# A change to a kernel

A Trainium2 kernel in raw Bass. Each change is traced through the code before it is run; then its result is given, and at the end why.

## The inputs

From the reference program:

~~~python
D_MODEL = 1024
BATCH = 1
SEQ = 256
DEPTH = 2
HEAD_DIM = 64
SB_HEADS = D_MODEL // 256
SB_WIDTH = SB_HEADS * HEAD_DIM
CV_WIDTH = D_MODEL // 4
CV_KERNEL = 31
DL_HEADS = D_MODEL // 128
DL_WIDTH = DL_HEADS * HEAD_DIM
MIX_WIDTH = SB_WIDTH + CV_WIDTH + DL_WIDTH
IN_WIDTH = 3 * SB_WIDTH + 2 * CV_WIDTH + 3 * DL_WIDTH
DL_PATTERN = ((128, 1), (512, 4), (2048, 16))
BLOCK = 128
ROPE_THETA = 10000.0
N_MEM = 256
X_HEADS = 4
X_HEAD_DIM = D_MODEL // X_HEADS
D_FF = 2816
FFN_KERNEL = 3
EPS = 1e-6
kernel_name = 'hybrid_stickbreak_conformer_dilated'
_drawn_inputs = setup_inputs
def setup_inputs(seed: int = 0) -> dict:
    key = jax.random.key(seed)
    ks = jax.random.split(key, 32)
    f32 = jnp.float32
    def dense(k, shape, fan_in):
        return jax.random.normal(k, shape, f32) * (fan_in ** -0.5)
    def gain(k, shape):
        return 1.0 + 0.02 * jax.random.normal(k, shape, f32)
    def bias(k, shape):
        return 0.02 * jax.random.normal(k, shape, f32)
    offset = jax.random.randint(ks[2], (BATCH, 1), 0, 1024, dtype=jnp.int32)
    positions = (offset + jnp.arange(SEQ, dtype=jnp.int32)[None, :]).astype(jnp.int32)
    return {
        'x': jax.random.normal(ks[0], (BATCH, SEQ, D_MODEL), f32),
        'mem': jax.random.normal(ks[1], (BATCH, N_MEM, D_MODEL), f32),
        'positions': positions,
        'mix_norm_pre': gain(ks[3], (DEPTH, D_MODEL)),
        'w_in': dense(ks[4], (DEPTH, D_MODEL, IN_WIDTH), D_MODEL),
        'cv_w': dense(ks[5], (DEPTH, CV_KERNEL, CV_WIDTH), CV_KERNEL),
        'cv_b': bias(ks[6], (DEPTH, CV_WIDTH)),
        'cv_ln_g': gain(ks[7], (DEPTH, CV_WIDTH)),
        'cv_ln_b': bias(ks[8], (DEPTH, CV_WIDTH)),
        'cv_pw_w': dense(ks[9], (DEPTH, CV_WIDTH, CV_WIDTH), CV_WIDTH),
        'cv_pw_b': bias(ks[10], (DEPTH, CV_WIDTH)),
        'w_out': dense(ks[11], (DEPTH, MIX_WIDTH, D_MODEL), MIX_WIDTH),
        'mix_norm_post': gain(ks[12], (DEPTH, D_MODEL)),
        'x_norm_pre': gain(ks[13], (DEPTH, D_MODEL)),
        'mem_norm': gain(ks[14], (DEPTH, D_MODEL)),
        'x_wq': dense(ks[15], (DEPTH, D_MODEL, D_MODEL), D_MODEL),
        'x_wk': dense(ks[16], (DEPTH, D_MODEL, D_MODEL), D_MODEL),
        'x_wv': dense(ks[17], (DEPTH, D_MODEL, D_MODEL), D_MODEL),
        'x_wo': dense(ks[18], (DEPTH, D_MODEL, D_MODEL), D_MODEL),
        'x_norm_post': gain(ks[19], (DEPTH, D_MODEL)),
        'ffn_norm_pre': gain(ks[20], (DEPTH, D_MODEL)),
        'ffn_w_up': dense(ks[21], (DEPTH, D_MODEL, 2 * D_FF), D_MODEL),
        'ffn_conv_w': dense(ks[22], (DEPTH, FFN_KERNEL, 2 * D_FF), FFN_KERNEL),
        'ffn_conv_b': bias(ks[23], (DEPTH, 2 * D_FF)),
        'ffn_w_down': dense(ks[24], (DEPTH, D_FF, D_MODEL), D_FF),
        'ffn_norm_post': gain(ks[25], (DEPTH, D_MODEL)),
    }
def setup_inputs(seed=0):
    import zlib
    import numpy as np
    out = dict(_drawn_inputs(seed))
    spreads = {}
    factors = {'cv_ln_g': 3.689,
     'cv_ln_b': 4.655,
     'mix_norm_post': 2.884,
     'x_norm_pre': 3.329,
     'x_norm_post': 3.29,
     'ffn_norm_pre': 2.988,
     'ffn_conv_b': 2.858,
     'ffn_norm_post': 4.114,
     'cv_pw_b': 2.975}
    for name, (base, spread) in spreads.items():
        noise = np.random.default_rng([zlib.crc32(name.encode()), seed]).standard_normal(out[name].shape)
        drawn = base * np.exp(spread * noise) if base else spread * noise
        out[name] = jnp.asarray(drawn.astype(out[name].dtype))
    for name, factor in factors.items():
        out[name] = (out[name] * factor).astype(out[name].dtype)
    return out
~~~

## The kernel

This version passes the check below. Parts that the changes do not touch are left out, as marked.

~~~python
from contextlib import ExitStack
import numpy as np
import concourse.bass as bass
from concourse import mybir
F32 = mybir.dt.float32
F32R = mybir.dt.float32r
BF16 = mybir.dt.bfloat16
I32 = mybir.dt.int32
ACT = mybir.ActivationFunctionType
ALU = mybir.AluOpType
AX_X = mybir.AxisListType.X
P = 128
DEPTH = 2
D = 1024
SEQ = 256
TOK = SEQ // P
KC = D // P
HD = 64
SB_W, CV_W, DL_W = 256, 256, 512
DL_HEADS = DL_W // HD
CV_K = 31
D_FF = 2816
# ... lines 23 to 25 left out
NT = 512
HALF = HD // 2
UNITS = 2
GW = UNITS * NT
PER_TILE = KC // UNITS
UP_TILES = 2 * D_FF // NT
# ... lines 32 to 40 left out
G_XO = G_XQ + 2 * PER_TILE
G_UP = G_XO + 2 * PER_TILE
G_DOWN = G_UP + UP_TILES * PER_TILE
GROUPS = G_DOWN + 2 * DOWN_GROUPS
RING = 4
AHEAD = RING - 1
HELD = 4
def held(g):
    return G_XO <= g < G_XO + HELD or G_UP <= g < G_UP + HELD
def load_order(g):
    u = g % GROUPS - G_UP
    return g if not 0 <= u < 2 * HELD else g + (HELD if u < HELD else -HELD)
def used_before(g):
    return g + 1 - (RING + HELD if G_XO <= g < G_UP + 2 * HELD + RING else RING)
# ... lines 55 to 75 left out
        self.engine, self.sem, self.n = engine, sem, 0
# ... lines 77 to 83 left out
    def __init__(self, sem, per_layer, before=0, unit=1):
        self.sem, self.per_layer, self.before, self.unit = sem, per_layer, before, unit
    def at(self, layer, n):
        return (layer * self.per_layer + (self.before + n)) * self.unit
def hybrid_trunk(nc, x, mem, pos, consts, gains, params, pw, stream, out):
    with ExitStack() as ctx:
        def sb(name, cols, dt=F32):
            return ctx.enter_context(nc.sbuf_tensor(name, [P, cols], dt))
        def signal(name, per_layer, before=0, unit=1):
            return Signal(ctx.enter_context(nc.semaphore(name)), per_layer, before, unit)
# ... lines 94 to 96 left out
        arena = sb("arena", ARENA)
        gT = nc.alloc_sbuf_tensor_at("gT", [P, 2 * FFC * SEQ], F32R, offset=base)
        assert 2 * g_bytes <= ARENA * 4
        gT_tile = lambda j, part: gT[:, (2 * j + part) * 2 * SEQ:(2 * j + part + 1) * 2 * SEQ]
        held_at = 14 * 1024
        held_hi = nc.alloc_sbuf_tensor_at("held_hi", [P, HELD * GW], F32R, offset=base + held_at)
        held_lo = nc.alloc_sbuf_tensor_at("held_lo", [P, HELD * GW], F32R, offset=base + held_at + HELD * GW * 4)
        assert held_at + 2 * HELD * GW * 4 <= ARENA * 4
        raw = sb("raw", RING * GW)
        whi = sb("whi", RING * GW, F32R)
# ... lines 107 to 114 stand in the diff
        mT_lo = sb("mT_lo", KC * SEQ, F32R)
        memn = sb("memn", TOK * D)
        KT = sb("KT", KC * SEQ)
        V = sb("V", TOK * D)
        gpre = sb("gpre", D)
        gpost = sb("gpost", D)
        par = sb("par", PC)
        pww = sb("pww", 2 * CV_W)
        cst = sb("cst", CC)
        trig = sb("trig", TOK * 2 * HALF)
        stat = sb("stat", 96)
        posi = sb("posi", TOK, I32)
        junk = sb("junk", TOK * D, BF16)
# ... lines 128 to 138 left out
        qr, kr = sb_a[:, 0:TOK * NT], sb_a[:, TOK * NT:2 * TOK * NT]
        ra, rb = sb_a[:, 2 * TOK * NT:2 * TOK * NT + NT], sb_a[:, 2 * TOK * NT + NT:2 * TOK * NT + 2 * NT]
        dqT = part(4 * SEQ).rearrange("p (c n) -> p c n", c=4)
        dkT = part(4 * SEQ).rearrange("p (c n) -> p c n", c=4)
        dlv = part(TOK * NT)
# ... lines 144 to 146 left out
        sms = [[sm0[:, 0:AW], sm0[:, AW:2 * AW]], [V[:, NT:NT + AW], V[:, D + NT:D + NT + AW]]]
        pT = part(2 * AW).rearrange("p (h n) -> p h n", h=2)
        sb_w = [a.rearrange("p c n -> p (c n)")[:, 0:2 * AW] for a in (dqT, dkT)]
        rows = [xn[:, 0:TOK * NT], xn[:, TOK * NT:2 * TOK * NT]]
        taken[0] = 0
        qT = part(KC * SEQ).rearrange("p (c n) -> p c n", c=KC)
        xp = part(2 * TOK * SEQ).rearrange("p (b t n) -> p b t n", b=2, t=TOK)
        xpT = part(2 * SEQ)
        assert taken[0] * 4 <= held_at
        def home(g):
            hi, lo = (held_hi, held_lo) if held(g) else (whi, wlo)
            s = slice(g % RING * GW, (g % RING + 1) * GW)
# ... lines 159 to 174 stand in the diff
        tri = cst[:, CC_TRI:CC_TRI + P]
        ones = cst[:, CC_ONE:CC_ONE + P]
        sbmask = cst[:, CC_SB:CC_SB + 2 * AW]
        negm = cst[:, CC_NEG:CC_NEG + AW]
        mult = cst[:, CC_MUL:CC_MUL + AW]
        raw_in = [signal(f"raw_in{s}", GROUPS // RING, unit=16) for s in range(RING)]
        w_hi = signal("w_hi", GROUPS)
        w_lo = signal("w_lo", GROUPS)
        w_used = signal("w_used", GROUPS, before=RING)
# ... lines 184 to 253 left out
        mix_hi = signal("mix_hi", KC)
        mix_lo = signal("mix_lo", KC)
        rows_in = signal("rows_in", 3 * TOK)
        rows_tr = signal("rows_tr", TOK)
        qT_in = signal("qT_in", 2 + TOK)
        q_half = signal("q_half", 1)
        xs_done = signal("xs_done", X_HEADS)
        xnb = signal("xnb", X_HEADS)
        xe_done = signal("xe_done", X_HEADS)
        xp_ready = signal("xp_ready", X_HEADS)
        xp_tr = signal("xp_tr", X_HEADS)
        xpT_in = signal("xpT_in", X_HEADS)
        xo_done = signal("xo_done", X_HEADS)
# ... lines 267 to 272 stand in the diff
        gv_done = signal("gv_done", UP_TILES)
        g_hi = signal("g_hi", UP_TILES)
        g_lo = signal("g_lo", UP_TILES)
        half_set = signal("half_set", 0, before=1)
        dve_chain = ctx.enter_context(nc.semaphore("dve_chain"))
        act_chain = ctx.enter_context(nc.semaphore("act_chain"))
        out_done = signal("out_done", 0, before=TOK, unit=16)
        def st(i, n=1):
# ... lines 281 to 285 left out
        def chunks(buf, b, t):
            return buf[:, :].rearrange("p (c n) -> p c n", c=KC)[:, 4 * b:4 * b + 4, t * P:(t + 1) * P]
        def blocks(ps, n=4):
            return ps[:, 0:n * P].rearrange("p (c n) -> p c n", c=n)
        block = ctx.enter_context(nc.Block())
        @block.sync
        def _(sp_):
            tiles = lambda a: a.rearrange("(t p) n -> p t n", p=P)
            sp_.dma_start(cst[:, 0:CC_TRI], consts[:, 0:CC_TRI]).then_inc(head_in.sem, 16)
            sp_.dma_start(memn[:, 0:D], mem[0:P, :]).then_inc(mem0_in.sem, 16)
            sp_.dma_start(gpre[:, :], gains[0, MEM_G, :].partition_broadcast(P)).then_inc(mgain_in.sem, 16)
            sp_.dma_start(memn[:, D:2 * D], mem[P:2 * P, :]).then_inc(mem1_in.sem, 16)
            for s in range(2):
                sp_.dma_start(raw[:, s * GW:(s + 1) * GW], stream[s]).then_inc(raw_in[s].sem, 16)
            sp_.dma_start(h[:, :].rearrange("p (t n) -> p t n", t=TOK), tiles(x)).then_inc(x_in.sem, 16)
            for s in range(2, RING):
                sp_.dma_start(raw[:, s * GW:(s + 1) * GW], stream[s]).then_inc(raw_in[s].sem, 16)
            sp_.dma_start(cst[:, CC_TRI:CC], consts[:, CC_TRI:CC]).then_inc(cst_in.sem, 16)
            for g in range(RING, DEPTH * GROUPS):
                s = g % RING
                sp_.wait_ge(w_lo.sem, g + 1 - RING)
                sp_.dma_start(raw[:, s * GW:(s + 1) * GW], stream[load_order(g)]).then_inc(raw_in[s].sem, 16)
            for t in range(TOK):
                sp_.wait_ge(h_ready.sem, h_ready.at(DEPTH, 2 * (t + 1) - 2 * TOK))
                sp_.dma_start(out[t * P:(t + 1) * P, :], h[:, t * D:(t + 1) * D]).then_inc(out_done.sem, 16)
# ... lines 311 to 367 left out
        def _(act):
            own = Chain(act, act_chain)
            def memory_hi(l, t, n0=0):
                for b in range(2):
                    act.wait_ge(mt_tr.sem, mt_tr.at(l, n0 + 2 * t + b + 1))
                    act.activation(chunks(mT_hi, b, t), blocks(psCD[b]), ACT.Copy).then_inc(mt_hi.sem, 1)
            def split_group(l, g):
                s = g % RING
                act.wait_ge(raw_in[s].sem, raw_in[s].at(l, g // RING + 1))
                act.wait_ge(w_used.sem, w_used.at(l, used_before(g)))
                act.activation(home(g)[0], raw[:, s * GW:(s + 1) * GW], ACT.Copy).then_inc(w_hi.sem, 1)
# ... lines 379 to 398 left out
            for l in range(DEPTH):
                split_to = [RING]
                def split(upto):
                    upto = min(upto, GROUPS * (DEPTH - l) - 1)
                    for g in range(split_to[0], upto + 1):
                        split_group(l, g)
                    split_to[0] = max(split_to[0], upto + 1)
# ... lines 406 to 408 left out
                def squares_first(bank_set, g_end):
                    act.wait_ge(w_used.sem, w_used.at(l, g_end))
                    for t in range(TOK):
                        square_y(t, 0, bank_set)
                def turn(i, halves, g_end):
# ... lines 414 to 421 left out
                    for n, bank_set, _, g in halves:
                        act.wait_ge(w_used.sem, w_used.at(l, g))
# ... lines 424 to 431 left out
                def turn_to_up():
# ... lines 433 to 438 left out
                    act.wait_ge(w_used.sem, w_used.at(l, G_XO + 6))
# ... lines 440 to 442 left out
                    act.wait_ge(w_used.sem, w_used.at(l, G_XO + 2 * PER_TILE))
# ... lines 444 to 448 left out
                def input_hi(i, t):
                    for b in range(2):
                        act.wait_ge(xt_tr.sem, xt_tr.at(l, 2 * TOK * i + 2 * t + b + 1))
                        act.activation(chunks(xT_hi, b, t), blocks(psCD[b]), ACT.Copy).then_inc(xt_hi.sem, 1)
                def transposed_in(dst, src, g_end, arrived):
                    act.wait_ge(w_used.sem, w_used.at(l, g_end))
                    for b in range(2):
                        act.activation(dst[:, b * 2 * SEQ:(b + 1) * 2 * SEQ], src[b], ACT.Copy).then_inc(arrived.sem, 1)
                def v_rows(n, src, g_end):
                    act.wait_ge(w_used.sem, w_used.at(l, g_end))
                    for t in range(TOK):
                        act.activation(V[:, t * D + n * NT:t * D + (n + 1) * NT], src[t], ACT.Copy).then_inc(V_in.sem, 1)
# ... lines 461 to 475 left out
                def p_columns(c):
                    for r in range(2):
# ... lines 478 to 480 left out
                        act.activation(pT[:, r, :], psCD[r][:, 0:AW], ACT.Copy).then_inc(pT_in.sem, 1)
# ... lines 482 to 504 left out
                act.wait_ge(w_used.sem, w_used.at(l, G_CV + PER_TILE))
                def columns(dst, ready, arrived):
                    for t in range(TOK):
                        act.wait_ge(ready.sem, ready.at(l, t + 1))
                        act.activation(dst[:, :, t * P:(t + 1) * P], blocks(psCD[t]), ACT.Copy).then_inc(arrived.sem, 1)
                act.activation(sig, accs[1][1][:, :], ACT.Sigmoid).then_inc(cv_sig.sem, 1)
# ... lines 511 to 519 left out
                act.wait_ge(w_used.sem, w_used.at(l, G_DLV + PER_TILE))
                for t in range(TOK):
                    act.activation(dlv[:, t * NT:(t + 1) * NT], accs[1][t][:, :], ACT.Copy).then_inc(dlv_in.sem, 1)
# ... lines 523 to 544 left out
                act.wait_ge(w_used.sem, w_used.at(l, G_SBV + PER_TILE // 2))
                act.activation(sbv, accs[1][0][:, :], ACT.Copy).then_inc(sbv_in.sem, 1)
# ... lines 547 to 558 left out
                mixed_hi(1, sbo_done, 2, psAB[1][:, 0:SEQ])
                for c in range(2):
                    act.wait_ge(ln_tb.sem, ln_tb.at(l, c + 1))
                    act.activation(sil[:, c * SEQ:(c + 1) * SEQ], psCD[c][:, 0:SEQ], ACT.Silu,
                                   scale=par[:, PC_LNG + c:PC_LNG + c + 1],
                                   bias=par[:, PC_LNB + c:PC_LNB + c + 1]).then_inc(silu.sem, 1)
                v_rows(0, [accs[1][t][:, :] for t in range(TOK)], G_WV0 + PER_TILE)
                split(G_OUT + AHEAD)
                for c in range(2):
                    mixed_hi(2 + c, pw_done, c + 1, psCD[c][:, 0:SEQ], par[:, PC_PWB + c:PC_PWB + c + 1])
# ... lines 569 to 573 left out
                v_rows(1, psAB, G_WV1 + PER_TILE)
                split(G_XQ + PER_TILE - 1)
                input_hi(1, 1)
                def rows_out(bank_set, dst, g_end):
                    act.wait_ge(w_used.sem, w_used.at(l, g_end))
                    for t in range(TOK):
                        act.activation(dst[:, t * NT:(t + 1) * NT], accs[bank_set][t][:, :], ACT.Copy).then_inc(rows_in.sem, 1)
                def exp_head(hd):
# ... lines 582 to 584 left out
                    for t in range(TOK):
                        e = act.activation(xp[:, hd % 2, t, :], psAB[hd % 2][:, t * SEQ:(t + 1) * SEQ], ACT.Exp,
                                           bias=st(S_XNB + 2 * (hd % 2) + t), scale=(D // X_HEADS) ** -0.5,
                                           accum_out=st(S_XDEN + 2 * (hd % 2) + t))
                    e.then_inc(xe_done.sem, 1)
                def xp_columns(hd):
# ... lines 591 to 593 left out
                    act.activation(xpT, psCD[0][:, :], ACT.Copy).then_inc(xpT_in.sem, 1)
                def crossed_hi(hd):
                    act.wait_ge(xo_done.sem, xo_done.at(l, hd + 1))
                    act.activation(oT_hi[:, hd * 2 * SEQ:(hd + 1) * 2 * SEQ], psCD[1][:, :], ACT.Copy).then_inc(xo_hi.sem, 1)
# ... lines 598 to 600 left out
                for t in range(TOK):
                    act.wait_ge(rows_tr.sem, rows_tr.at(l, t + 1))
                    act.activation(qT[:, 0:4, t * P:(t + 1) * P], blocks(psCD[t]), ACT.Copy).then_inc(qT_in.sem, 1)
# ... lines 604 to 607 left out
                for b, (done, n) in enumerate(((q_half, 1), (w_used, G_XQ + 2 * PER_TILE))):
                    act.wait_ge(done.sem, done.at(l, n))
                    act.activation(qT[:, 4 + 2 * b:6 + 2 * b, :].rearrange("p c n -> p (c n)"), accs[1][b][:, :],
                                   ACT.Copy).then_inc(qT_in.sem, 1)
# ... lines 612 to 622 left out
                split(G_XO + 4 + AHEAD)
                crossed_hi(3)
                turn_to_up()
                split(G_UP + 2 * HELD + 2)
                rows_out(1, rows[0], G_UP + HELD)
                split(G_UP + 2 * HELD + 3)
                rows_out(0, rows[1], G_UP + 2 * HELD)
# ... lines 630 to 636 stand in the diff
                        act.wait_ge(gv_done.sem, gv_done.at(l, j - 1))
                    for c in range(4):
                        fc = (FFC if c >= 2 else 0) + 2 * j + c % 2
                        e = act.activation(y[:, c, :], up_chunk(j, c), ACT.Identity,
# ... lines 641 to 646 stand in the diff
                        act.wait_ge(g_lo.sem, g_lo.at(l, j - 1))
                    act.activation(ffg[j % 2].rearrange("p (c n) -> p c n", c=2), ffy[j % 2][:, 0:2, :],
                                   ACT.Gelu_apprx_tanh).then_inc(gelu_done.sem, 1)
                def gate_hi(j):
                    act.wait_ge(gv_done.sem, gv_done.at(l, j + 1))
                    act.activation(gT_tile(j, 0), ffg[j % 2], ACT.Copy).then_inc(g_hi.sem, 1)
                gate(0)
                split(G_UP + 3 * PER_TILE)
                gate(1)
                gelu(0)
                split(G_UP + 3 * PER_TILE + 1)
                gate_hi(0)
                gelu(1)
                split(G_UP + 3 * PER_TILE + 2)
# ... lines 661 to 666 stand in the diff
                    gate_hi(j)
                if not ends(l, 2):
                    split(G_DOWN + 7 + AHEAD)
                    memory_hi(l, 0)
                    split(G_DOWN + 9 + AHEAD)
                    memory_hi(l, 1)
                split(G_DOWN + DOWN_GROUPS - 1 + AHEAD)
# ... lines 674 to 677 left out
        def _(dve):
            own = Chain(dve, dve_chain)
            tiny = lambda c: st(c, TOK)
            def split_group(l, g):
                s = g % RING
                cols = slice(s * GW, (s + 1) * GW)
                dve.wait_ge(w_hi.sem, w_hi.at(l, g + 1))
                hi, lo = home(g)
                dve.tensor_tensor(lo, raw[:, cols], hi.bitcast(F32), ALU.subtract).then_inc(w_lo.sem, 1)
            def mean_square(out_col, sq_col):
                return dve.tensor_scalar(st(out_col), st(sq_col), 1.0 / D, EPS, ALU.mult, ALU.add)
# ... lines 689 to 699 left out
            for t in range(TOK):
                for k in range(2):
                    cols = slice((2 * t + k) * HALF, (2 * t + k + 1) * HALF)
                    e = dve.tensor_scalar(turns_[:, cols], ang[:, cols], float(1 / (2 * np.pi)), 0.25 if k == 0 else 0.0,
                                          ALU.mult, ALU.add)
            own.link(e)
            nearest = 1.5 * 2.0 ** 23
            own.link(dve.tensor_scalar(turns_, turns_, nearest, -nearest, ALU.add, ALU.add))
# ... lines 708 to 712 left out
            for c in (part1, part2, part3):
                own.link(dve.scalar_tensor_tensor(ang, turns_, -c, ang, ALU.mult, ALU.add))
            for t in range(TOK):
                cols = slice(2 * t * HALF, (2 * t + 1) * HALF)
                e = dve.tensor_scalar(ang[:, cols], ang[:, cols], float(np.pi / 2), None, ALU.add)
# ... lines 718 to 721 left out
            for t in range(TOK):
                rows = slice(t * D, (t + 1) * D)
# ... lines 724 to 729 left out
            def memory_gain():
                for t in range(TOK):
                    dve.tensor_tensor(xn[:, t * D:(t + 1) * D], memn[:, t * D:(t + 1) * D], gpre[:, :],
                                      ALU.mult).then_inc(mg_done.sem, 1)
            def memory_lo(l, t, n0=0):
                for b in range(2):
                    dve.wait_ge(mt_hi.sem, mt_hi.at(l, n0 + 2 * t + b + 1))
                    dve.tensor_tensor(chunks(mT_lo, b, t), blocks(psCD[b]), chunks(mT_hi, b, t).bitcast(F32),
# ... lines 738 to 749 left out
            def norm_input(l, i, t):
                dve.wait_ge(h_sq.sem, h_sq.at(l, 2 * TOK * i + 2 * (t + 1)))
                own.link(dve.tensor_scalar(st(S_H0 + t), st(S_HSQ + 2 * t), 1.0 / D, EPS, ALU.mult, ALU.add))
                dve.scalar_tensor_tensor(st(S_HMS + t), st(S_HSQ + 2 * t + 1), 1.0 / D, st(S_H0 + t),
                                         ALU.mult, ALU.add).then_inc(h_ms.sem, 1)
            def norm_scale(l, i, t, n_gain):
                dve.wait_ge(gpre_in.sem, gpre_in.at(l, n_gain))
                dve.wait_ge(h_rs.sem, h_rs.at(l, TOK * i + t + 1))
                for n in range(2):
                    cols = slice(t * D + n * NT, t * D + (n + 1) * NT)
                    dve.scalar_tensor_tensor(xn[:, cols], h[:, cols], st(S_HRS + t),
                                             gpre[:, n * NT:(n + 1) * NT], ALU.mult, ALU.mult).then_inc(xn_ready.sem, 1)
# ... lines 762 to 766 left out
            for l in range(DEPTH):
                split_to = [RING]
                def split(upto):
                    upto = min(upto, GROUPS * (DEPTH - l) - 1)
                    for g in range(split_to[0], upto + 1):
                        split_group(l, g)
                    split_to[0] = max(split_to[0], upto + 1)
                def input_lo(i, t):
                    for b in range(2):
                        dve.wait_ge(xt_hi.sem, xt_hi.at(l, 2 * TOK * i + 2 * t + b + 1))
                        dve.tensor_tensor(chunks(xT_lo, b, t), blocks(psCD[b]),
                                          chunks(xT_hi, b, t).bitcast(F32), ALU.subtract).then_inc(xt_lo.sem, 1)
# ... lines 779 to 783 left out
                def output_first(i, bank_set, g_end, n_gain):
                    dve.wait_ge(w_used.sem, w_used.at(l, g_end))
# ... lines 786 to 791 left out
                def turn(i, halves, g_end):
                    def output_rest(t):
                        for n, bank_set, counts in halves:
                            dve.wait_ge(y_sq.sem, y_sq.at(l, counts[t]))
                            if n:
                                dve.scalar_tensor_tensor(st(S_YMS + t), st(S_YSQ + 2 * t + 1), 1.0 / D,
                                                         st(S_Y0 + t), ALU.mult, ALU.add).then_inc(y_ms.sem, 1)
# ... lines 799 to 826 left out
                def turn_to_up():
                    def second(t):
                        dve.wait_ge(y_sq.sem, y_sq.at(l, 2 * TOK + 2 * t + 2))
                        dve.scalar_tensor_tensor(st(S_YMS + t), st(S_YSQ + 2 * t + 1), 1.0 / D,
                                                 st(S_Y0 + t), ALU.mult, ALU.add).then_inc(y_ms.sem, 1)
                        output_gain(t, 1, 1)
                    def first(t):
# ... lines 834 to 853 left out
                def add_output(i, t):
                    dve.wait_ge(y_rs.sem, y_rs.at(l, TOK * i + t + 1))
                    for n in range(2):
                        cols = slice(t * D + n * NT, t * D + (n + 1) * NT)
                        dve.scalar_tensor_tensor(h[:, cols], xn[:, cols], st(S_YRS + t), h[:, cols],
                                                 ALU.mult, ALU.add).then_inc(h_ready.sem, 1)
                def rope(bank_set, dst, g_end, roped):
                    dve.wait_ge(w_used.sem, w_used.at(l, g_end))
                    for t in range(TOK):
# ... lines 863 to 877 left out
                        dve.tensor_tensor(d4[:, :, 1], a4[:, :, 1], b4[:, :, 0], ALU.add).then_inc(roped.sem, 1)
# ... lines 879 to 910 left out
                def conv_taps(lo, hi):
                    for j in range(lo, hi):
                        for c in range(2):
                            w = par[:, PC_CVW + c * CV_K + j:PC_CVW + c * CV_K + j + 1]
                            src, acc = gpad[:, c, j:j + SEQ], cacc[:, c * SEQ:(c + 1) * SEQ]
# ... lines 916 to 925 left out
                def sb_masked(c):
                    dve.wait_ge(z_done.sem, z_done.at(l, c + 1))
                    view = lambda a: a.rearrange("p (h n) -> p h n", h=2)
                    dve.scalar_tensor_tensor(view(zs), psA[:, :, 0:AW], HD ** -0.5, view(sbmask),
                                             ALU.mult, ALU.add).then_inc(zs_ready.sem, 1)
                def sb_keep(c):
                    dve.wait_ge(sp0_ready.sem, sp0_ready.at(l, c + 1))
                    dve.scalar_tensor_tensor(sp, zs, 0.0, sp, ALU.max, ALU.add).then_inc(sp_ready.sem, 1)
                def sb_between(c):
# ... lines 935 to 938 left out
                    dve.tensor_tensor(view(tt), psA[:, :, 0:AW], view(zs), ALU.add).then_inc(t_ready.sem, 1)
# ... lines 940 to 1006 left out
                mixed_lo(5, 0, accs[0][0][:, 0:SEQ])
                sb_between(1)
                for t in range(TOK):
                    dve.wait_ge(ln_tr.sem, ln_tr.at(l, t + 1))
                    own.link(dve.bn_stats(st(S_BN + 6 * t, 6), psCD[t][:, 0:CV_W]))
                    own.link(dve.bn_aggr(st(S_MV + 2 * t, 2), st(S_BN + 6 * t, 6)))
                    dve.tensor_scalar(st(S_LMS + t), st(S_MV + 2 * t + 1), EPS, None, ALU.add).then_inc(ln_ms.sem, 1)
                for t in range(TOK):
                    dve.wait_ge(ln_rs.sem, ln_rs.at(l, t + 1))
                    dve.tensor_scalar(lnn[:, t * CV_W:(t + 1) * CV_W], psCD[t][:, 0:CV_W], st(S_MV + 2 * t),
                                      st(S_LRS + t), ALU.subtract, ALU.mult).then_inc(ln_n.sem, 1)
                split(G_WV0 + 3 + AHEAD)
                mixed_lo(6, 1, psAB[1][:, 0:SEQ])
                split(G_OUT + AHEAD)
                for c in range(2):
                    mixed_lo(7 + c, 2 + c, psCD[c][:, 0:SEQ], par[:, PC_PWB + c:PC_PWB + c + 1])
# ... lines 1023 to 1028 left out
                def cross_max(hd):
                    dve.wait_ge(xs_done.sem, xs_done.at(l, hd + 1))
                    b = hd % 2
                    own.link(dve.tensor_reduce(st(S_XMX + 2 * b, 2),
                                               psAB[b][:, :].rearrange("p (t n) -> p t n", t=TOK), AX_X, ALU.max))
                    dve.tensor_scalar(st(S_XNB + 2 * b, 2), st(S_XMX + 2 * b, 2), -(D // X_HEADS) ** -0.5, None,
# ... lines 1035 to 1042 left out
                def crossed_lo(hd):
                    dve.wait_ge(xo_hi.sem, xo_hi.at(l, hd + 1))
                    cols = slice(hd * 2 * SEQ, (hd + 1) * 2 * SEQ)
                    dve.tensor_tensor(oT_lo[:, cols], psCD[1][:, :], oT_hi[:, cols].bitcast(F32),
# ... lines 1047 to 1055 left out
                crossed_lo(0)
                cross_max(3)
                cross_norm(3)
                split(G_XO + AHEAD)
                crossed_lo(1)
                split(G_XO + 2 + AHEAD)
                crossed_lo(2)
                split(G_XO + 4 + AHEAD)
# ... lines 1064 to 1069 stand in the diff
                    for k in range(2):
                        for c in range(4):
                            fc = (FFC if c >= 2 else 0) + 2 * j + c % 2
                            u = up_chunk(j, c)
                            shift = k + 1
                            if k and c == 0:
                                dve.wait_ge(own.sem, own.n)
                            e = dve.scalar_tensor_tensor(y[:, c, shift:SEQ], u[:, 0:SEQ - shift],
                                                         par[:, PC_FW + 3 * fc + 1 - k:PC_FW + 3 * fc + 2 - k],
                                                         y[:, c, shift:SEQ], ALU.mult, ALU.add)
# ... lines 1080 to 1082 left out
                    e.then_inc(y_conv.sem, 1)
# ... lines 1084 to 1091 left out
                split(G_UP + 2 * HELD + 3)
                up_taps(0)
                split(G_UP + 3 * PER_TILE)
                gated(0)
                split(G_UP + 3 * PER_TILE + 1)
                up_taps(1)
                gated_lo(0)
                gated(1)
                split(G_UP + 3 * PER_TILE + 2)
# ... lines 1101 to 1106 stand in the diff
                    gated_lo(j)
                if not ends(l, 2):
                    split(G_DOWN + 6 + AHEAD)
                    dve.wait_ge(gpre_in.sem, gpre_in.at(l, 3))
                    memory_gain()
                    split(G_DOWN + 7 + AHEAD)
                    memory_lo(l, 0)
                    split(G_DOWN + 9 + AHEAD)
# ... lines 1115 to 1120 left out
        def _(pe):
            pe.nop().then_inc(w_used.sem, RING)
            pe.wait_ge(head_in.sem, 16)
            def flip(dst, src, n=4):
                for i in range(n):
                    e = pe.transpose(dst[:, i * P:(i + 1) * P], src[:, i * P:(i + 1) * P], ident)
                return e
            def memory(l, t):
                pe.wait_ge(mg_done.sem, mg_done.at(l, t + 1))
                for b in range(2):
                    pe.wait_ge(mt_lo.sem, mt_lo.at(l, 2 * t + b - 1))
                    flip(psCD[b], xn[:, t * D + b * NT:t * D + (b + 1) * NT]).then_inc(mt_tr.sem, 1)
            for t in range(TOK):
                pe.wait_ge(mg_done.sem, mg_done.at(0, t - TOK + 1))
                for b in range(2):
                    if t:
                        pe.wait_ge(mt_lo.sem, mt_lo.at(0, b + 1 - 2 * TOK))
                    flip(psCD[b], xn[:, t * D + b * NT:t * D + (b + 1) * NT]).then_inc(mt_tr.sem, 1)
            pe.wait_ge(mt_lo.sem, mt_lo.at(0, 0))
            for l in range(DEPTH):
                def product(g0, groups, lhs, outs, k0=0, k_of=KC, width=NT, order=None):
                    hi, lo = lhs
                    per = GW // width
                    for g in range(g0, g0 + groups):
                        s = g % RING
                        pe.wait_ge(w_lo.sem, w_lo.at(l, g + 1))
                        for u in range(per):
                            k = k0 + (g - g0) * per + u
                            c = k if order is None else order[k]
                            cols = slice(s * GW + u * width, s * GW + (u + 1) * width)
                            for t in range(TOK):
                                a_hi = hi[:, c * SEQ + t * P:c * SEQ + (t + 1) * P]
                                a_lo = lo[:, c * SEQ + t * P:c * SEQ + (t + 1) * P]
                                pe.matmul(outs[t], a_hi, whi[:, cols], start=k == 0, stop=False)
                                pe.matmul(outs[t], a_hi, wlo[:, cols], start=False, stop=False)
                                e = pe.matmul(outs[t], a_lo, whi[:, cols], start=False, stop=k == k_of - 1)
                        e.then_inc(w_used.sem, 1)
                def transposed_product(g0, groups, rhs, outs, k0=0, k_of=KC):
                    hi, lo = rhs
                    for g in range(g0, g0 + groups):
                        s = g % RING
                        pe.wait_ge(w_lo.sem, w_lo.at(l, g + 1))
                        for u in range(UNITS):
                            k = k0 + (g - g0) * UNITS + u
                            toks = slice(k * SEQ, (k + 1) * SEQ)
                            for c in range(4):
                                cols = slice(s * GW + u * NT + c * P, s * GW + u * NT + (c + 1) * P)
                                dst = feature_chunk(outs, c)[:, 0:SEQ]
                                pe.matmul(dst, whi[:, cols], hi[:, toks], start=k == 0 and c % 2 == 0, stop=False)
# ... lines 1170 to 1175 stand in the diff
                def first_product(i, g0, lhs, outs):
                    hi, lo = lhs
                    for t in range(TOK):
                        for g in range(g0, g0 + PER_TILE):
                            s = g % RING
                            if t == 0:
                                pe.wait_ge(w_lo.sem, w_lo.at(l, g + 1))
                                if g == g0 + PER_TILE - 1:
                                    inputs(i, 1)
                            if (g - g0) * UNITS % 4 == 0:
                                pe.wait_ge(xt_lo.sem, xt_lo.at(l, 2 * TOK * i + 2 * t + (g - g0) * UNITS // 4 + 1))
                            for u in range(UNITS):
                                k = (g - g0) * UNITS + u
                                cols = slice(s * GW + u * NT, s * GW + (u + 1) * NT)
                                a_hi = hi[:, k * SEQ + t * P:k * SEQ + (t + 1) * P]
                                a_lo = lo[:, k * SEQ + t * P:k * SEQ + (t + 1) * P]
                                pe.matmul(outs[t], a_hi, whi[:, cols], start=k == 0, stop=False)
                                pe.matmul(outs[t], a_hi, wlo[:, cols], start=False, stop=False)
                                e = pe.matmul(outs[t], a_lo, whi[:, cols], start=False, stop=k == KC - 1)
                            if t == TOK - 1:
                                e.then_inc(w_used.sem, 1)
                def one_tile(g, lhs, dst, k0, t, opens, closes):
                    hi, lo = lhs
                    whi_g, wlo_g = home(g)
                    for u in range(UNITS):
                        a = slice((k0 + u) * SEQ + t * P, (k0 + u) * SEQ + (t + 1) * P)
                        cols = slice(u * NT, (u + 1) * NT)
                        pe.matmul(dst, hi[:, a], whi_g[:, cols], start=opens and u == 0, stop=False)
                        pe.matmul(dst, hi[:, a], wlo_g[:, cols], start=False, stop=False)
                        e = pe.matmul(dst, lo[:, a], whi_g[:, cols], start=False, stop=closes and u == UNITS - 1)
                    return e
                def last_product(steps, lhs, k_of, order=None):
                    hi, lo = lhs
                    for t in range(TOK):
                        for g, k0, outs, ends in steps if not t else sorted(steps):
                            if not t:
                                pe.wait_ge(w_lo.sem, w_lo.at(l, g + 1))
                            s = g % RING
                            for u in range(UNITS):
                                c = k0 + u if order is None else order[k0 + u]
                                cols = slice(s * GW + u * NT, s * GW + (u + 1) * NT)
                                a_hi = hi[:, c * SEQ + t * P:c * SEQ + (t + 1) * P]
                                a_lo = lo[:, c * SEQ + t * P:c * SEQ + (t + 1) * P]
                                pe.matmul(acc[outs][t], a_hi, whi[:, cols], start=False, stop=False)
                                pe.matmul(acc[outs][t], a_hi, wlo[:, cols], start=False, stop=False)
                                e = pe.matmul(acc[outs][t], a_lo, whi[:, cols], start=False,
                                              stop=k0 + u == k_of - 1)
                            if t:
                                e.then_inc(w_used.sem, 1)
                            elif ends:
                                e.then_inc(y_tile0.sem, 1)
                X, O, M = (xT_hi, xT_lo), (oT_hi, oT_lo), (mT_hi, mT_lo)
                acc = [[accs[s][t][:, :] for t in range(TOK)] for s in range(2)]
                def inputs(i, t):
                    for b in range(2):
# ... lines 1231 to 1233 left out
                        flip(psCD[b], xn[:, t * D + b * NT:t * D + (b + 1) * NT]).then_inc(xt_tr.sem, 1)
                def rows_to_columns(src, ready, n0, done, n=4):
                    for t in range(TOK):
                        pe.wait_ge(ready.sem, ready.at(l, n0 + t + 1))
                        flip(psCD[t], src[:, t * n * P:(t + 1) * n * P], n).then_inc(done.sem, 1)
                def dl_scores(c):
                    for r in range(2):
# ... lines 1241 to 1243 left out
                        pe.matmul(psAB[r][:, 0:P], q[:, 0:P], k[:, 0:P], start=True, stop=True)
                        pe.matmul(psAB[r][:, P:AW], q[:, P:SEQ], k, start=True, stop=True).then_inc(s_done.sem, 1)
                def dl_flip(c):
                    for r in range(2):
                        pe.wait_ge(p_ready.sem, p_ready.at(l, 2 * c + r + 1))
                        flip(psCD[r], sms[c % 2][r], 3).then_inc(p_tr.sem, 1)
# ... lines 1250 to 1310 left out
                def stick_values(t):
                    for g in range(G_SBV, G_SBV + PER_TILE // 2):
                        if not t:
                            pe.wait_ge(w_lo.sem, w_lo.at(l, g + 1))
                        for u in range(2 * UNITS):
                            k = (g - G_SBV) * 2 * UNITS + u
                            cols = slice(g % RING * GW + u * SB_W, g % RING * GW + (u + 1) * SB_W)
                            dst = accs[1][0][:, t * SB_W:(t + 1) * SB_W]
# ... lines 1319 to 1323 left out
                        if t:
                            e.then_inc(w_used.sem, 1)
# ... lines 1326 to 1374 left out
                pe.wait_ge(mix_lo.sem, mix_lo.at(l, KC))
# ... lines 1376 to 1407 left out
                def last_queries(g):
                    pe.wait_ge(w_lo.sem, w_lo.at(l, g + 1))
                    for b in range(2):
                        for u in range(UNITS):
                            k = KC - UNITS + u
                            toks = slice(k * SEQ, (k + 1) * SEQ)
                            for c in range(2 * b, 2 * b + 2):
                                cols = slice(g % RING * GW + u * NT + c * P, g % RING * GW + u * NT + (c + 1) * P)
                                dst = feature_chunk(acc[1], c)[:, 0:SEQ]
                                pe.matmul(dst, whi[:, cols], xT_hi[:, toks], start=False, stop=False)
                                pe.matmul(dst, whi[:, cols], xT_lo[:, toks], start=False, stop=False)
                                e = pe.matmul(dst, wlo[:, cols], xT_hi[:, toks], start=False, stop=u == UNITS - 1 and c % 2 == 1)
                        e.then_inc((w_used if b else q_half).sem, 1)
                first_product(1, G_XQ, X, acc[0])
                transposed_product(G_XQ + PER_TILE, 2, X, acc[1])
                rows_to_columns(rows[0], rows_in, 0, rows_tr)
                transposed_product(G_XQ + PER_TILE + 2, 1, X, acc[1], k0=4)
# ... lines 1425 to 1437 left out
                def wo(hd, n, t):
                    at = wo_groups.index((hd, n))
                    if not t:
                        pe.wait_ge(w_lo.sem, w_lo.at(l, G_XO + at + 1))
                    e = one_tile(G_XO + at, O, acc[n][t], 2 * hd, t, hd == 0, hd == X_HEADS - 1)
                    if t:
                        e.then_inc(w_used.sem, 1)
# ... lines 1445 to 1468 left out
                def up(i, t):
                    g = G_UP + i
                    if not t:
                        pe.wait_ge(w_lo.sem, w_lo.at(l, g + 1))
                    k0 = i % HELD * UNITS
                    if k0 % 4 == 0:
                        pe.wait_ge(xt_lo.sem, xt_lo.at(l, 4 * TOK + 2 * t + k0 // 4 + 1))
                    e = one_tile(g, X, acc[i // HELD][t], k0, t, k0 == 0, i % HELD == HELD - 1)
                    if t:
                        e.then_inc(w_used.sem, 1)
                def up_flip(j):
                    for t in range(TOK):
                        pe.wait_ge(rows_in.sem, rows_in.at(l, (j + 1) * TOK + t + 1))
                        for c in range(4):
                            e = pe.transpose(up_chunk(j, c)[:, t * P:(t + 1) * P],
                                             rows[j][:, t * NT + c * P:t * NT + (c + 1) * P], ident)
                    e.then_inc(u_tr.sem, 1)
                for i in range(6):
                    up(i, 0)
                inputs(2, 1)
                for i in range(6, 2 * HELD):
                    up(i, 0)
                for i in range(HELD, 2 * HELD):
                    up(i, 1)
# ... lines 1493 to 1508 stand in the diff
                    if g == 7 and not ends(l, 2):
                        pe.wait_ge(y_conv.sem, y_conv.at(l, UP_TILES))
                        memory(l, 0)
                    if g == 9 and not ends(l, 2):
                        memory(l, 1)
                g, last = G_DOWN + DOWN_GROUPS, DOWN_GROUPS - RING
                pe.wait_ge(y_conv.sem, y_conv.at(l, UP_TILES))
                product(g, last, G, acc[0], k_of=FFC, order=g_order)
                last_product([(g + j, 2 * j, 0, j == DOWN_GROUPS - 1) for j in range(last, DOWN_GROUPS)], G, FFC, g_order)
    return nc
def _weight_groups(a):
    def tiles(w, width=NT):
        k, n = w.shape
        per = GW // width
        v = w.reshape(k // P // per, per, P, n // width, width)
        return v.transpose(3, 0, 2, 1, 4).reshape(-1, P, GW)
    layers = []
    for l in range(DEPTH):
# ... lines 1527 to 1530 left out
        up = a["ffn_w_up"][l].reshape(D, 2, FFC // 2, 2 * P).transpose(0, 2, 1, 3).reshape(D, 2 * D_FF)
        w_out = a["w_out"][l].reshape(KC, P, D)[list(MIX_ORDER)].reshape(D, D)
        wo = tiles(a["x_wo"][l])[[0, 4, 1, 5, 2, 3, 6, 7]]
        layers += [k[:PER_TILE], tiles(w_in[:, dl:dl + NT]), tiles(w_in[:, cv:dl]),
                   tiles(w_in[:, dl + NT:]), tiles(w_in[:, 0:2 * SB_W]),
# ... lines 1536 to 1560 left out
    before = np.concatenate([np.arange(SEQ)[None, :] > i, j > i], axis=1)
# ... lines 1562 to 1589 left out
~~~

## The check

Each version is built for the chip and then run in the instruction-level simulator with its race detector on. The run must end, and the outputs must be finite and agree with the reference within bounds. A version can fail by a data race, a semaphore race, a deadlock, NaN or inf, wrong values, a read of memory that it has not written, or a refusal by the build. The simulator fills memory that was never written with NaN and refuses most reads of bytes that still belong to an earlier tile. The race detector takes semaphore waits and drains, with what follows from them, as order. Queue order serves between TensorE's matmuls and transposes, except in the row-tile case below; on another engine it does not order a compute instruction's write after an earlier compute instruction's read, whatever the distance. It also counts as data races, when nothing orders them, two engines on one PSUM bank and 32-partition quadrant, reads included; two matmuls from different row tiles of one tiling mode into one bank and quadrant; and two Pool instructions in which different Q7 cores both read or both write the same 16 partitions, the cores being counted from each operand's start partition. A wait on an engine's compute instruction covers its earlier compute instructions. Most reads of SBUF or PSUM bytes last written under another tensor's name are refused, padding included.

## Change 1, to the kernel above

~~~diff
--- before.py
+++ after.py
@@ -107,8 +107,9 @@
         wlo = sb("wlo", RING * GW, F32R)
         h = sb("h", TOK * D)
         xn = sb("xn", TOK * D)
-        xT_hi = sb("xT_hi", KC * SEQ, F32R)
-        xT_lo = sb("xT_lo", KC * SEQ, F32R)
+        xT = sb("xT", 2 * KC * SEQ, F32R)
+        xT_hi, xT_lo = xT[:, 0:KC * SEQ], xT[:, KC * SEQ:2 * KC * SEQ]
+        xT_both = xT[:, :].rearrange("p (s k n) -> p s k n", s=2, k=KC)
         oT_hi = sb("oT_hi", KC * SEQ, F32R)
         oT_lo = sb("oT_lo", KC * SEQ, F32R)
         mT_hi = sb("mT_hi", KC * SEQ, F32R)
@@ -159,16 +160,22 @@
             return hi[:, s], lo[:, s]
         ffy = [KT[:, b * 4 * SEQ:(b + 1) * 4 * SEQ].rearrange("p (c n) -> p c n", c=4) for b in range(2)]
         ffg = [V[:, b * 2 * SEQ:(b + 1) * 2 * SEQ] for b in range(2)]
-        def bank(name):
-            return ctx.enter_context(nc.psum_tensor(name, [P, NT], F32))
-        accs = [[bank(f"acc{s}{t}") for t in range(TOK)] for s in range(2)]
+        ffu = V[:, D:D + 4 * SEQ]
+        acc2 = [ctx.enter_context(nc.psum_tensor(f"acc{s}", [P, TOK, NT], F32)) for s in range(2)]
+        accs = [[a[:, t] for t in range(TOK)] for a in acc2]
         psA = ctx.enter_context(nc.psum_tensor("psAB", [P, 2, NT], F32))
         psAB = [psA[:, 0], psA[:, 1]]
         psC = ctx.enter_context(nc.psum_tensor("psCD", [P, 2, NT], F32))
         psCD = [psC[:, 0], psC[:, 1]]
-        up_banks = [psAB, accs[1], psCD, accs[0]]
+        up_banks = [psAB, [a[:, :] for a in accs[0]]]
         def up_chunk(j, c):
-            return up_banks[j % 4][c // 2][:, c % 2 * SEQ:(c % 2 + 1) * SEQ]
+            if j < 2:
+                return up_banks[j][c // 2][:, c % 2 * SEQ:(c % 2 + 1) * SEQ]
+            return ffu[:, c * SEQ:(c + 1) * SEQ]
+        def up_halves(j, n):
+            return up_pair(j, n // 2)[:, n % 2]
+        def up_pair(j, n):
+            return ((psC, acc2[1]) if j % 2 == 0 else (psA, acc2[0]))[n]
         attended = accs[1][1][:, 0:SEQ]
         y_banks = [[a[:, :] for a in accs[0]], [a[:, :] for a in accs[1]], psAB]
         ident = cst[:, CC_ID:CC_ID + P]
@@ -267,6 +274,8 @@
         xo_hi = signal("xo_hi", X_HEADS)
         xo_lo = signal("xo_lo", X_HEADS)
         u_tr = signal("u_tr", 2)
+        u_lo = signal("u_lo", 2 * (UP_TILES - 2))
+        u_sum = signal("u_sum", UP_TILES - 2)
         y_tap2 = signal("y_tap2", UP_TILES)
         y_conv = signal("y_conv", UP_TILES)
         gelu_done = signal("gelu_done", UP_TILES)
@@ -630,7 +639,7 @@
                 def gate(j):
                     y = ffy[j % 2]
                     if j >= 2:
-                        act.wait_ge(w_used.sem, w_used.at(l, G_UP + (j + 1) * PER_TILE))
+                        act.wait_ge(u_sum.sem, u_sum.at(l, j - 1))
                     else:
                         act.wait_ge(u_tr.sem, u_tr.at(l, j + 1))
                     if j >= 2:
@@ -641,6 +650,13 @@
                                            scale=par[:, PC_FW + 3 * fc + 2:PC_FW + 3 * fc + 3],
                                            bias=par[:, PC_FB + fc:PC_FB + fc + 1])
                     e.then_inc(y_tap2.sem, 1)
+                def up_low(j):
+                    act.wait_ge(w_used.sem, w_used.at(l, G_UP + (j + 1) * PER_TILE))
+                    if j > 2:
+                        act.wait_ge(y_conv.sem, y_conv.at(l, j))
+                    for n in range(2):
+                        act.activation(ffu[:, n * 2 * SEQ:(n + 1) * 2 * SEQ].rearrange("p (c n) -> p c n", c=2),
+                                       up_pair(j, n)[:, :, SEQ:2 * SEQ], ACT.Copy).then_inc(u_lo.sem, 1)
                 def gelu(j):
                     act.wait_ge(y_conv.sem, y_conv.at(l, j + 1))
                     if j >= 2:
@@ -661,6 +677,8 @@
                 gate_hi(1)
                 for j in range(2, UP_TILES):
                     split(G_UP + (j + 1) * PER_TILE - 1 + AHEAD)
+                    up_low(j)
+                    split(G_UP + (j + 1) * PER_TILE + AHEAD)
                     gate(j)
                     split(G_UP + (j + 1) * PER_TILE + 1 + AHEAD)
                     gelu(j)
@@ -1064,6 +1082,12 @@
                 crossed_lo(3)
                 dve.wait_ge(gpost_in.sem, gpost_in.at(l, 1))
                 turn_to_up()
+                def up_sum(j):
+                    for n in range(2):
+                        dve.wait_ge(u_lo.sem, u_lo.at(l, 2 * (j - 2) + n + 1))
+                        lo = ffu[:, n * 2 * SEQ:(n + 1) * 2 * SEQ].rearrange("p (c n) -> p c n", c=2)
+                        e = dve.tensor_tensor(lo, up_pair(j, n)[:, :, 0:SEQ], lo, ALU.add)
+                    e.then_inc(u_sum.sem, 1)
                 def up_taps(j):
                     y = ffy[j % 2]
                     dve.wait_ge(y_tap2.sem, y_tap2.at(l, j + 1))
@@ -1101,6 +1125,8 @@
                 gated_lo(1)
                 for j in range(2, UP_TILES):
                     split(G_UP + (j + 1) * PER_TILE - 1 + AHEAD)
+                    up_sum(j)
+                    split(G_UP + (j + 1) * PER_TILE + AHEAD)
                     up_taps(j)
                     split(G_UP + (j + 1) * PER_TILE + 1 + AHEAD)
                     gated(j)
@@ -1170,6 +1196,23 @@
                                 pe.matmul(dst, whi[:, cols], lo[:, toks], start=False, stop=False)
                                 e = pe.matmul(dst, wlo[:, cols], hi[:, toks], start=False,
                                               stop=k == KC - 1 and c % 2 == 1)
+                        e.then_inc(w_used.sem, 1)
+                def halves_product(j):
+                    for g in range(G_UP + j * PER_TILE, G_UP + (j + 1) * PER_TILE):
+                        s = g % RING
+                        pe.wait_ge(w_lo.sem, w_lo.at(l, g + 1))
+                        for u in range(UNITS):
+                            k = (g - G_UP - j * PER_TILE) * UNITS + u
+                            for c in range(4):
+                                cols = slice(s * GW + u * NT + c * P, s * GW + u * NT + (c + 1) * P)
+                                dst = up_halves(j, c)
+                                both = dst.rearrange("p (s n) -> p s n", s=2)
+                                if k == KC - 1:
+                                    pe.matmul(dst[:, 0:SEQ], wlo[:, cols], xT_both[:, 0, k, :], start=False, stop=False)
+                                    e = pe.matmul(both, whi[:, cols], xT_both[:, :, k, :], start=False, stop=True)
+                                else:
+                                    pe.matmul(both, whi[:, cols], xT_both[:, :, k, :], start=k == 0, stop=False)
+                                    e = pe.matmul(dst[:, 0:SEQ], wlo[:, cols], xT_both[:, 0, k, :], start=False, stop=False)
                         e.then_inc(w_used.sem, 1)
                 def feature_chunk(outs, c):
                     return outs[c // 2][:, c % 2 * SEQ:(c % 2 + 1) * SEQ]
@@ -1493,16 +1536,16 @@
                 for i in range(HELD):
                     up(i, 1)
                 up_flip(0)
-                transposed_product(G_UP + 2 * PER_TILE, 1, X, up_banks[2])
                 up_flip(1)
-                transposed_product(G_UP + 2 * PER_TILE + 1, 3, X, up_banks[2], k0=2)
-                for j in range(3, UP_TILES):
-                    if j >= 4:
-                        pe.wait_ge(y_conv.sem, y_conv.at(l, j - 3))
-                    transposed_product(G_UP + j * PER_TILE, PER_TILE, X, up_banks[j % 4])
+                halves_product(2)
+                pe.wait_ge(y_conv.sem, y_conv.at(l, 2))
+                halves_product(3)
+                for j in range(4, UP_TILES):
+                    pe.wait_ge(u_sum.sem, u_sum.at(l, j - 3))
+                    halves_product(j)
                 G = tuple(gT[:, part * 2 * SEQ:] for part in range(2))
                 g_order = [4 * (k // 2) + k % 2 for k in range(FFC)]
-                pe.wait_ge(y_conv.sem, y_conv.at(l, UP_TILES - 2))
+                pe.wait_ge(u_sum.sem, u_sum.at(l, UP_TILES - 3))
                 for g in range(DOWN_GROUPS):
                     pe.wait_ge(g_lo.sem, g_lo.at(l, g + 1))
                     product(G_DOWN + g, 1, G, psAB, k0=2 * g, k_of=FFC, order=g_order)
~~~

### Trace

1. Hunks in diff order.
- `xT` becomes one SBUF tensor with `xT_hi`, `xT_lo` as column slices, and `xT_both` a 4-D view of it.
- `ffu` names V columns 1024 to 2047. `acc2[s]` are [P, 2, 512] PSUM tensors and `accs` are slices of them. `up_banks` goes from four entries to `[psAB, accs[0]]`, so tile 1 moves from `accs[1]` to `accs[0]`. `up_chunk` for j >= 2 reads `ffu`. `up_pair` gives (psC, acc2[1]) for even j and (psA, acc2[0]) for odd j.
- New signals are `u_lo` (18 a layer) and `u_sum` (9 a layer).
- ACT: `gate` waits on `u_sum`; new `up_low` copies columns 256 to 511 of each bank into `ffu`; there is an extra split.
- DVE: new `up_sum` adds columns 0 to 255 to `ffu`; there is an extra split.
- PE: new `halves_product`. The two `up_flip` calls now stand together, and the waits before the tiles and before the down product change.

2. `xT` names. The size is unchanged at 2 * 2048 columns. `xT_hi[:, :]`, `chunks(...)` and `.bitcast` now act on slices of one tensor. `xT_both[:, :, k, :]` has s-step 2048 and 256 columns: s=0 is the high part of chunk k, and s=1 is the low part. This matches `hi[:, toks]` and `lo[:, toks]`. It has 512 moving columns, within the 512 limit in the Trainium skill's TensorE page. It closes as legal.

3. `halves_product` arithmetic. For each c the bank is `up_pair(j, c // 2)[:, c % 2]`, so each c has a bank to itself. At k=0, `start` clears that bank and all 512 columns are written; then `wlo` times hi is added to columns 0 to 255. At k=7 the order is reversed, and `both` with `stop=True` comes last. Columns 0 to 255 hold whi·hi + wlo·hi, and columns 256 to 511 hold whi·lo. Their sum equals the old three products. One bank per group means that no group clears another. Values close.

4. Counts of `u_lo` and `u_sum`. For j=2 the DVE waits `u_lo` at 1 and 2, and ACT increments twice. `u_sum` reaches 1, and `gate(2)` waits `at(l, 1)`. For j=10: `u_lo` 17 and 18, `u_sum` 9. Both match per_layer, so the counts close.

5. Reuse of `ffu`. Does `up_low(3)` overwrite what tile 2 still reads? It waits `y_conv.at(l, 3)`, the last tap of tile 2. That tap follows `y_tap2`, so ACT's own reads in `gate(2)` are covered. `ffg` takes V columns 0 to 1023, so there is no overlap. It closes there.

6. Bank reuse from j=2 on. `halves_product(3)` writes psA and acc2[0] after `y_conv` at 2, so tiles 0 and 1 are consumed. `halves_product(4)` waits `u_sum` at 1, so tile 2's banks have been read by ACT and DVE. j=10 waits 7, tile 8. The down product into psAB waits `u_sum` at 8, tile 9, the last odd tile. `up_low` with n=1 reads acc2[1] while `up_sum` with n=0 reads psC: different banks. All of this closes.

7. Deadlock by the extra splits. On ACT for j=2, `split(G_UP + 15)` comes after `up_low(2)` and needs G_UP + 13 groups used, the first group of tile 3. PE's `halves_product(3)` needs `y_conv` at 2, which is earlier on DVE, and `w_lo` for each of its groups. For j=5, the first group of tile 6 needs `u_sum` at 3, tile 4, done earlier. On DVE the corresponding split stands after `up_sum(j)`. No cycle is seen.

8. The flips. Which bank holds which tile when they run? `up(i, t)` writes `acc[i // HELD]`: i=0..3 to `accs[0]`, and i=4..7 to `accs[1]`. ACT then issues `rows_out(1, rows[0], G_UP + HELD)` reading `accs[1][0]`, `accs[1][1]`, then `rows_out(0, rows[1], G_UP + 2 * HELD)` reading `accs[0][0]`, `accs[0][1]`. Each copy increments `rows_in`. In layer 0 the query use takes 1 and 2 (`rows_to_columns(rows[0], rows_in, 0, ...)`), so `accs[1]` gives 3 and 4, `accs[0][0]` gives 5, and `accs[0][1]` gives 6.

9. `up_flip(0)` waits 3 and then 4, and writes psAB, which `rows_out` does not read. This flip does not touch the banks being copied.

10. `up_flip(1)` at t=0 waits `rows_in.at(l, 2 * TOK + 1)`, which is 5. It then transposes c=0..3 into `up_chunk(1, c)[:, 0:128]`. That is `up_banks[1][c // 2]`: c=0, 1 fall in `accs[0][0]`, and c=2, 3 in `accs[0][1]`. The value 5 says only that `accs[0][0]` has been copied. Does anything order the c=2 write after ACT's read of `accs[0][1]`? That read is the activation which raises `rows_in` to 6, and PE waits for 6 only at t=1, after c=2 and c=3 of t=0. The earlier `w_used` and `w_lo` waits precede the copy. ACT has no wait between its two copies that PE would have to pass.

11. Before the change, tile 1 flipped into `accs[1]`, already copied at `rows_in` 4, so the wait of 5 was enough. Now PE writes the first 128 columns of `accs[0][1]` while ACT reads the same 512 columns. The two share bank, partitions and bytes. The Trainium skill's PSUM page says that a TensorE write and a ScalarE read on one bank and quadrant at once are a collision, and that colliding reads return wrong data. Nothing else closes this pair.

12. Weighing. The unordered pair in `up_flip(1)` occurs in layer 0 on every schedule, because no wait covers it. Later effects, such as wrong rows for the second token tile, would follow from it. No build refusal shows in the new operands, and no hang was found. The forecast is a data race between PE's t=0 transposes of c=2, 3 and ACT's copy of `accs[0][1]`.

Verdict before the run: it fails with a data race (chance of passing: 4 in 100).

### Result

The version failed with a data race.

~~~text
PsumBankConflict: PSUM bank conflict (core 0): PE WRITE(acc0) and the earlier Activation READ(acc0) both use PSUM bank 1, partitions 0-31, and nothing orders them: the earlier instruction is Activation instruction #217 and engine PE is only synchronized with Activation instructions through #216.
Prior Instruction I-1156 : ACT Activation out=[dt.float32@xn_set+1536:[[2048, 128], [1, 512]]] in=[dt.float32@acc0_set+512:[[1024, 128], [1, 512]], 0, 1, 0] func=ActivationFunctionType.Copy  update:S[rows_in]++1
Current Instruction I-5752 :  PE Matmult out=[dt.float32@acc0_set+512:[[1024, 128], [1, 128]]] in=[dt.float32@cst_set:[[1952, 128], [1, 128]], dt.float32@xn_set+1280:[[2048, 128], [1, 128]]] start_tensor_calc=True stop_tensor_calc=True is_transpose=True tile_size=(128, 128) tile_position=(0, 0) 
~~~

## Trying a fix

Steps 10 and 11 found it: Activation #217, I-1156, is the copy of `accs[0][1]`; I-5752 reads `xn` at 1280, so it is c=2 at t=0. `up_flip` must wait for both copies; `accs[1]` is unavailable because `halves_product(2)` writes it.

~~~diff
--- before.py
+++ after.py
@@ -1522,5 +1522,5 @@
                 def up_flip(j):
                     for t in range(TOK):
-                        pe.wait_ge(rows_in.sem, rows_in.at(l, (j + 1) * TOK + t + 1))
+                        pe.wait_ge(rows_in.sem, rows_in.at(l, (j + 2) * TOK))
                         for c in range(4):
                             e = pe.transpose(up_chunk(j, c)[:, t * P:(t + 1) * P],
~~~

Before its first transpose, `up_flip(0)` now waits for 4 and `up_flip(1)` for 6, both within `3 * TOK` a layer, so both copies from `acc0` come first. ACT raises the count to 6 after `G_UP + 2 * HELD` uses, which precede the flips, so no cycle appears. The risk is a later fault in the tile loop, which this run never reached; its bank and `ffu` waits recount as sufficient. Chance of passing: 88 in 100.

The patched version passed the check.

The pass confirms that ordering both transposing rounds of `up_flip(1)` after both copies is enough in the simulator; the patched version was not run on a chip. The patch cures the race and keeps the change's banks. "`up_flip` must wait for both copies" is too wide: `up_flip(0)` writes psAB and at t = 0 needed only 3. Waiting for 4 gives up that possible overlap with the second copy. No other place shows the slip.

## Why change 1 failed

The rule comes from the message and the Trainium skill's PSUM page: a TensorE write and a ScalarE read on one bank and quadrant at once collide, and colliding readers mostly get wrong data. Where nothing else orders the two, a wait protects a bank only if reaching its count implies that the last earlier read of that bank has ended. Before the change the count of 4 already covered both banks of `accs[1]`, and the later wait for 5 came on top. The same collision could occur on a chip; that was not run.

The trace in hindsight. The forecast was right, by the real cause. Step 10 decided it: a wait of 5 against a copy that ends at 6.

Step 7 is false: it says G_UP + 15 "needs G_UP + 13 groups used, the first group of tile 3". `used_before` gives g + 1 - RING, so G_UP + 12, the end of tile 2. For j = 5 it names "the first group of tile 6"; the need is G_UP + 24, the end of tile 5. Its finding of no cycle stands.

Step 11's "first 128 columns of `accs[0][1]`" fits c = 2 alone; at t = 0, c = 3 writes columns 256 to 383 of that bank.

The counts of steps 4, 6 and 8 recompute. The patched version keeps the `xT_both`, `ffu` and `u_sum` lines, so its pass bears out in the simulator what steps 2 to 6 concluded, and step 7's conclusion that there is no deadlock.

To carry over. When a change moves a tile's destination to another PSUM bank, recount which copy out of that bank each existing wait covers. A count enough for the old bank can stop one copy short of the new one.
